# A change to a kernel

A Trainium2 kernel in raw Bass. Each change is traced through the code before it is run; then its result is given, and at the end why.

## The inputs

From the reference program:

~~~python
D_MODEL = 1024
BATCH = 1
SEQ = 1024
DEPTH = 1
CHUNK = 64
HEAD_DIM = 64
SB_HEADS = D_MODEL // 4 // HEAD_DIM
SB_WIDTH = SB_HEADS * HEAD_DIM
SB_BLOCK = 128
LRU_WIDTH = D_MODEL // 2
LRU_BLOCKS = 8
LRU_BLOCK_DIM = LRU_WIDTH // LRU_BLOCKS
LRU_C = 8.0
CONV_WIDTH = 4
SWA_HEADS = D_MODEL // 4 // HEAD_DIM
SWA_KV_HEADS = 2
SWA_GROUP = SWA_HEADS // SWA_KV_HEADS
SWA_WIDTH = SWA_HEADS * HEAD_DIM
SWA_KV_WIDTH = SWA_KV_HEADS * HEAD_DIM
WINDOW = 128
WINDOW_CHUNKS = WINDOW // CHUNK
REL_BUCKETS = 32
REL_MAX_DIST = 128
D_MIX = SB_WIDTH + LRU_WIDTH + SWA_WIDTH
D_IN = 3 * SB_WIDTH + 2 * LRU_WIDTH + SWA_WIDTH + 2 * SWA_KV_WIDTH
D_FF = 4 * D_MODEL
EPS = 1e-6
NEG_INF = -1e30
kernel_name = "hymba_style_sb_rglru_swa_encoder"
_drawn_inputs = setup_inputs
def setup_inputs(seed: int = 0) -> dict:
    key = jax.random.key(seed)
    ks = jax.random.split(key, 20)
    f32 = jnp.float32
    L = DEPTH
    def nrm(k, shape, scale):
        return jax.random.normal(k, shape, f32) * scale
    def gain(k, shape):
        return 1.0 + 0.05 * jax.random.normal(k, shape, f32)
    a0 = jax.random.uniform(ks[10], (L, LRU_WIDTH), f32, 0.9, 0.999)
    return {
        "x": jax.random.normal(ks[0], (BATCH, SEQ, D_MODEL), f32),
        "g_pre_mix": gain(ks[1], (L, D_MODEL)),
        "w_in": nrm(ks[2], (L, D_MODEL, D_IN), D_MODEL ** -0.5),
        "conv_w": nrm(ks[3], (L, CONV_WIDTH, LRU_WIDTH), CONV_WIDTH ** -0.5),
        "conv_b": nrm(ks[4], (L, LRU_WIDTH), 0.01),
        "lru_wa": nrm(ks[5], (L, LRU_BLOCKS, LRU_BLOCK_DIM, LRU_BLOCK_DIM), LRU_BLOCK_DIM ** -0.5),
        "lru_ba": nrm(ks[6], (L, LRU_WIDTH), 0.01),
        "lru_wx": nrm(ks[7], (L, LRU_BLOCKS, LRU_BLOCK_DIM, LRU_BLOCK_DIM), LRU_BLOCK_DIM ** -0.5),
        "lru_bx": nrm(ks[8], (L, LRU_WIDTH), 0.01),
        "lru_lambda": jnp.log(a0) - jnp.log1p(-a0),
        "swa_sinks": nrm(ks[9], (L, SWA_HEADS), 0.5),
        "rel_bias": nrm(ks[11], (REL_BUCKETS, SWA_HEADS), 0.5),
        "g_group": gain(ks[12], (L, D_MIX)),
        "w_out": nrm(ks[13], (L, D_MIX, D_MODEL), D_MIX ** -0.5),
        "g_post_mix": gain(ks[14], (L, D_MODEL)),
        "g_pre_mlp": gain(ks[15], (L, D_MODEL)),
        "w_ff_in": nrm(ks[16], (L, D_MODEL, D_FF), D_MODEL ** -0.5),
        "w_ff_out": nrm(ks[17], (L, D_FF, D_MODEL), D_FF ** -0.5),
        "g_post_mlp": gain(ks[18], (L, D_MODEL)),
    }
def setup_inputs(seed=0):
    import zlib
    import numpy as np
    out = dict(_drawn_inputs(seed))
    spreads = {}
    factors = {'lru_ba': 41.591, 'lru_bx': 29.392, 'swa_sinks': 200.0}
    for name, (base, spread) in spreads.items():
        noise = np.random.default_rng([zlib.crc32(name.encode()), seed]).standard_normal(out[name].shape)
        drawn = base * np.exp(spread * noise) if base else spread * noise
        out[name] = __import__('jax').numpy.asarray(drawn.astype(out[name].dtype))
    for name, factor in factors.items():
        out[name] = (out[name] * factor).astype(out[name].dtype)
    return out
~~~

## The kernel

This version passes the check below. Parts that the changes do not touch are left out, as marked.

~~~python
import math
from contextlib import ExitStack
import numpy as np
import concourse.bass as bass
from concourse import mybir
F32 = mybir.dt.float32
F32R = mybir.dt.float32r
U32 = mybir.dt.uint32
ALU = mybir.AluOpType
ACT = mybir.ActivationFunctionType
AX_X = mybir.AxisListType.X
P = 128
BANK = 512
S = 1024
D = 1024
HEAD = 64
CHUNK = 64
DFF = 4 * D
LRU_TILES = 4
EPS = 1e-6
NEG_INF = -1e30
SIGN = 0x80000000
LRU_C = 8.0
CONV_WIDTH = 4
# ... lines 25 to 27 left out
TOK = S // P
KD = D // P
HALVES = S // BANK
GRANULE = 256
IN_COLS = [768, 1024, 1280, 1536, 0, 256, 1792, 2048, 512]
N_IN = len(IN_COLS)
# ... lines 34 to 36 left out
CHUNK_FF = 1024
STAGES = 2 * DFF // CHUNK_FF
PRODUCTS = 7
P1, P2, P6, P5, P7, P3, P4 = range(PRODUCTS)
FRESH = (P1, P2, P5, P4)
A_SLOTS, B_SLOTS = 3, 4
COLUMNS = {"g_pre_mix": KD, "g_pre_mlp": KD, "g_group": KD, "conv_w": CONV_WIDTH * LRU_TILES,
           "conv_b": LRU_TILES, "lru_ba": LRU_TILES, "lru_bx": LRU_TILES, "lru_lambda": LRU_TILES}
# ... lines 45 to 54 left out
def encoder_layer(nc, x, w_in, lru_wa, lru_wx, swa_sinks, rel_bias, w_out, g_post_mix, w_ff_in,
# ... lines 56 to 58 left out
    with ExitStack() as ctx:
        K = 1024
        base = (nc.sbuf_base + 31) // 32 * 32
        ACT_AT, W_AT, STAGE_AT, Y_AT, X_AT, WORK_AT, CONST_AT = (
# ... lines 63 to 67 left out
        def const(name, width):
            t = at(name, [P, width], cursor[0])
            cursor[0] += (4 * width + 31) // 32 * 32
            return t
        def sem(name):
            return ctx.enter_context(nc.semaphore(name))
# ... lines 74 to 103 left out
        stage = at("stage", [P, 2, 1024], STAGE_AT)
# ... lines 105 to 114 left out
                      at("out_gained3", [P, 2, D], ACT_AT + 32 * K))
        work = at("work", [P, 6, S], WORK_AT)
# ... lines 117 to 123 stand in the diff
            columns_c[:, at:at + width] for at, width in zip(first, COLUMNS.values()))
        norm_x, eps_row = conv_w_c[:, 0:TOK], conv_w_c[:, TOK:2 * TOK]
# ... lines 126 to 132 stand in the diff
        sumsq_b = const("sumsq_b", TOK)
        var_b = const("var_b", TOK)
        var = const("var", 3 * TOK)
        ln_var = const("ln_var", 3 * TOK)
        rs0 = const("rs0", 3 * TOK)
        rs_t = const("rs_t", 3 * TOK)
        rstd = const("rstd", 3 * TOK)
# ... lines 140 to 147 left out
        rel_slide = work[0:CHUNK, 2, 0:4 * P].rearrange("p (h k) -> p h k", h=4)
        ps = ctx.enter_context(nc.psum_tensor("ps", [P, 8, BANK], F32))
        wt_slots = (work[:, 4, :], work[:, 5, :], rs_row)
        win_p = (work[:, 1, :], work[:, 3, :], sb_w[:, 2, :], sb_w[:, 3, :])
        win_bank = (4, 6, 0, 2)
        x_loaded = [sem(f"x_loaded{i}") for i in range(4)]
        xt_loaded = [sem(f"xt_loaded{i}") for i in range(len(XT_PARTS))]
# ... lines 155 to 160 stand in the diff
        tables_ready, flip_ready = sem("tables_ready"), sem("flip_ready")
        ident_ready = sem("ident_ready")
# ... lines 163 to 165 left out
        band_ready, band_copied = sem("band_ready"), sem("band_copied")
# ... lines 167 to 173 left out
        proj_ready, proj_copied = sem("proj_ready"), sem("proj_copied")
# ... lines 175 to 181 left out
        win_scores, win_max, win_exp, win_probs = (
            sem("win_scores"), sem("win_max"), sem("win_exp"), sem("win_probs"))
        turned_ready, turned_copied = sem("turned_ready"), sem("turned_copied")
        win_out, win_copied = sem("win_out"), sem("win_copied")
# ... lines 186 to 191 left out
        grp_sq, grp_sum, grp_var, grp_rs0, mix_hi, mix_lo = (
            sem("grp_sq"), sem("grp_sum"), sem("grp_var"), sem("grp_rs0"),
# ... lines 194 to 216 left out
        def proj_tile(g, n):
            if g < 4:
                return xr[:, 2 * g + n, :]
            if g == C_KV:
                return xr[:, 8 + n, :]
            return y[:, 2 * min(g - 4, 2) + n, :]
# ... lines 223 to 229 stand in the diff
        def w_slot(t, slot, kind):
            v = t[:, slot, :]
# ... lines 232 to 273 left out
        def slot_free(eng, g):
            if 2 <= g < N_IN + 2:
                eng.wait_ge(proj_ready, 4 * (g - 1))
            elif g >= N_IN + 2:
                eng.wait_ge(y_ready, banks_out(g - 1 - N_IN))
# ... lines 279 to 287 left out
        def win_piece(h, c=0):
            return 2 * h + c
# ... lines 290 to 293 left out
        def turned_slot(i):
            return wt_slots[i % 3]
# ... lines 296 to 306 left out
        N_PRODUCTS = PRODUCTS * STAGES
# ... lines 308 to 345 left out
        def _(sp):
            def half_granule(dst, src, piece, slot):
                if not (isinstance(piece, int) and piece < 2):
                    sp.wait_ge(w_lo_ready, piece - 1)
                sp.dma_start(dst, src).then_inc(stage_loaded[slot], 16)
            def load_in(g, w, col):
                for s in range(2):
                    half_granule(stage[:, s, :].rearrange("p (k n) -> p k n", k=4),
                                 w[BANK * s:BANK * (s + 1), bass.ds(col, GRANULE)]
                                 .rearrange("(k p) n -> p k n", p=P), 2 * g + s, s)
            def load_out(g, w, rows, col):
                for s in range(2):
# ... lines 358 to 363 stand in the diff
                sp.dma_start(xt[:, k0:k1, toks], x_turned[P * k0:P * k1, toks]
                             .rearrange("(k p) n -> p k n", p=P)).then_inc(xt_loaded[i], 16)
            def load_quarter(q):
                s, odd = divmod(q, 2)
                sp.dma_start(stage[:, s, BANK * odd:BANK * (odd + 1)]
# ... lines 369 to 371 left out
                    .then_inc(stage_loaded[s] if odd else quarter_loaded[s], 16)
# ... lines 373 to 386 left out
            sp.wait_ge(rel_copied, 1)
            sp.dma_start(rel_dram, rel_row).then_inc(rel_stored, 16)
# ... lines 389 to 396 stand in the diff
                    r = HEAD * (blk % 2)
                    sp.dma_start(gate_w[r:r + HEAD, m, blk // 2, r:r + HEAD], w[0, blk])\
                        .then_inc(gate_w_loaded, 16)
            for g in range(2, N_IN):
# ... lines 401 to 408 stand in the diff
                    .then_inc(xb_loaded[0], 16)
            sp.wait_ge(pv_done, len(UNITS))
            sp.dma_start(rs_row[:, :], g_post_mix.partition_broadcast(P)).then_inc(rows_loaded, 16)
            sp.wait_ge(mix_lo, KD)
            sp.wait_ge(grp_sq, KD)
            for i in range(4):
                sp.dma_start(work[:, i, :], x[0, P * (i + 4):P * (i + 5), :])\
                    .then_inc(xb_loaded[1], 16)
            def block_of(s, i, j):
                at_chunk = CHUNK_FF * (s // 2)
                if s % 2:
                    rows, cols = at_chunk + BANK * i, BANK * j
                    w = w_ff_out[0]
                else:
                    rows, cols = BANK * i, at_chunk + BANK * j
# ... lines 424 to 438 left out
            sp.dma_start(rs_row[:, :], g_post_mlp.partition_broadcast(P)).then_inc(rows_loaded, 16)
# ... lines 440 to 462 left out
        def _(pool):
            n = [0]
            def after(ins):
                n[0] += 1
                ins.then_inc(pool_step, 1)
                pool.wait_ge(pool_step, n[0])
# ... lines 469 to 526 left out
        def _(pe):
# ... lines 528 to 534 left out
            def first_granule(half):
                whi, wlo = w_slot(w_hi, 0, "in"), w_slot(w_lo, 0, "in")
                toks = slice(BANK * half, BANK * (half + 1))
                for k in range(KD):
                    pe.wait_ge(u_lo_ready, KD * half + k + 1)
                    if half == 0 and k % 2 == 0:
                        pe.wait_ge(w_lo_ready if k % 4 else quarter_lo, k // 4 + 1)
                    for n in range(2):
# ... lines 543 to 547 left out
                        if k == KD - 1:
                            mm.then_inc(proj_ready, 1)
            def feature_major(g, n, half):
                whi, wlo = w_slot(w_hi, g % 2, "in"), w_slot(w_lo, g % 2, "in")
                for k in range(KD):
                    cols = slice(P * n, P * (n + 1))
                    toks = slice(BANK * half, BANK * (half + 1))
                    mm = three_passes(ps[:, proj_bank(g, n, half), :],
# ... lines 556 to 558 left out
                mm.then_inc(proj_ready, 1)
            def spread_norms():
                pe.wait_ge(rstd_ready, 1)
                pe.wait_ge(tables_ready, 1)
                for i in range(TOK):
                    mm = nc.tensor.matmul(ps[:, 5 + 2 * (i // 4), P * (i % 4):P * (i % 4 + 1)],
                                          rstd[:, i:i + 1].to_broadcast([P, P]), ident[:, :],
                                          start=True, stop=True)
                mm.then_inc(rs_spread, 1)
            def token_major(slot, a_hi, a_lo, s, ks, bank, first=0, last=OUT_K - 1):
                whi, wlo = w_slot(w_hi, slot, "out"), w_slot(w_lo, slot, "out")
                for k in ks:
                    toks = slice(P * s, P * (s + 1))
                    mm = three_passes(ps[:, bank, :],
# ... lines 573 to 579 left out
            def gates(c):
                pe.wait_ge(conv_ready, c + 1)
# ... lines 582 to 588 stand in the diff
                    for half in range(HALVES):
                        mm = nc.tensor.matmul(ps[:, 4 + 2 * m + half, :], gate_w[:, m, c, :],
                                              work[:, 0, BANK * half:BANK * (half + 1)],
                                              start=True, stop=True)
                mm.then_inc(gates_ready, 1)
            def group_sums(grp, bank, squares):
                pe.wait_ge(sq_summed, grp + 1)
                for i in range(TOK):
                    mm = nc.tensor.matmul(ps[:, bank, i:i + 1], squares[:, P * i:P * (i + 1)],
# ... lines 598 to 624 stand in the diff
                if half == 0:
                    pe.wait_ge(rel_loaded, 32)
                    nc.tensor.matmul(ps[0:4, 4, 0:REL_SPAN + 1], rel_c[0:REL_BUCKETS, :], onehot_c,
                                     start=True, stop=True).then_inc(rel_summed, 1)
            for g in range(1, N_IN):
                pe.wait_ge(w_lo_ready, 2 * (g + 1))
                for half in range(HALVES):
                    for n in range(2):
# ... lines 633 to 637 left out
                        elif f >= 8:
                            pe.wait_ge(proj_copied, f - 7 if g == 2 else f - 3)
# ... lines 640 to 642 left out
                        if f == 8:
                            pe.wait_ge(proj_copied, 8)
                            pe.wait_ge(rel_back, 16)
                            nc.tensor.matmul(ps[:, 5, :], flip, work[0:CHUNK, 2, 0:4 * P],
                                             start=True, stop=True).then_inc(band_ready, 1)
                        if 4 * g + 2 * half + n in GATES_AFTER:
# ... lines 649 to 655 stand in the diff
            def turn_v(part):
                if part == 0:
                    pe.wait_ge(cv_copied, 2)
                for i in range(4 * part, 4 * part + 4):
                    if part and i % 2 == 0:
                        pe.wait_ge(v_copied, i // 2 - 1)
                    for a in range(2):
                        mm = nc.tensor.transpose(ps[:, 4 + i // 2 % 2, 256 * (i % 2) + P * a:
                                                    256 * (i % 2) + P * (a + 1)],
                                                 sv_t[a][:, P * i:P * (i + 1)], ident[:, :])
                mm.then_inc(v_turned, 1)
            def turn_cv():
                for i in range(TOK):
                    if i % 4 == 0:
                        pe.wait_ge(turned_copied, i // 4 + 1)
                    mm = nc.tensor.transpose(ps[:, 4 + i // 4, P * (i % 4):P * (i % 4 + 1)],
                                             cv_t[:, P * i:P * (i + 1)], ident[:, :])
                mm.then_inc(cv_turned, 1)
            def turn(i, c, n_blocks):
                for b in range(n_blocks):
                    mm = nc.tensor.transpose(ps[:, piece_bank(i), P * b:P * (b + 1)],
                                             c[:, P * b:P * (b + 1)], ident[:, :])
                mm.then_inc(turned_ready, 1)
            def window_turn(h):
                pe.wait_ge(win_probs, h + 1)
                for c in range(2):
                    i = win_piece(h, c)
                    if h == 2:
                        pe.wait_ge(v_copied, 4)
# ... lines 685 to 708 stand in the diff
                if u == 0:
                    pe.wait_ge(win_max, 4)
                else:
                    pe.wait_ge(left_ready, 2 * u)
                    pe.wait_ge(beta_ready, 2 * u)
                    if u == SPREAD_UNIT:
                        pe.wait_ge(grp_var, 2)
                for c in range(pieces(2 * u)):
                    cols = slice(BANK * c, min(BANK * (c + 1), keys(2 * u)))
                    for a in range(2):
                        rows = slice(HEAD * a, HEAD * (a + 1))
                        mm = nc.tensor.matmul(ps[:, 2 * a + c, 0:cols.stop - cols.start],
                                              sq_t[p][rows, P * t:P * (t + 1)],
                                              sk_t[p][rows, cols], start=True, stop=True)
                mm.then_inc(z_ready, 1)
            def head_turn(n):
                pe.wait_ge(w_ready, n + 1)
                for c in range(pieces(n)):
                    i = piece(n, c)
                    pe.wait_ge(turned_copied, i - 1)
                    stop = min(BANK * (c + 1), keys(n))
                    turn(i, sb_w[:, n % 4, BANK * c:stop], (stop - BANK * c) // P)
            def weighted(u):
# ... lines 732 to 734 left out
                pe.wait_ge(turned_copied, piece(2 * u + 2))
# ... lines 736 to 739 left out
                for j in range(t + 1):
                    for a in range(2):
                        mm = nc.tensor.matmul(
# ... lines 743 to 746 left out
                mm.then_inc(pv_done, 1)
            def recurrent_out(n, ks=range(OUT_K)):
                g, s = divmod(n, TOK)
                if s == 0 and ks[0] == 0:
                    pe.wait_ge(w_lo_ready, 2 * (N_IN + g + 1))
                if ks[0]:
                    pass
                elif n == 0:
                    pe.wait_ge(mix_lo, 4)
                    pe.wait_ge(turned_copied, 4)
                elif n < N_EARLY:
                    pe.wait_ge(row_copied, n)
                elif n == N_EARLY:
                    pe.wait_ge(row_copied, N_EARLY)
                else:
                    pe.wait_ge(turned_copied, piece(HEADS))
                mm = token_major((N_IN + g) % 2, f_hi, f_lo, s, ks, bank_out(n))
# ... lines 764 to 773 stand in the diff
            window_out(0, 1)
            turn_v(1)
            scores(0)
# ... lines 777 to 800 left out
            def turn_hidden_inputs(ts):
                for t in ts:
                    half, k = divmod(t, KD)
                    pe.wait_ge(hn_ready, 4 * (half + 1))
                    if t < 4:
                        pe.wait_ge(grp_var, 3)
# ... lines 807 to 814 left out
                    mm.then_inc(xt_ready, 1)
            for e, (s, g) in enumerate(OUT_ORDER):
# ... lines 817 to 819 left out
                if s == 0:
                    pe.wait_ge(w_lo_ready, 2 * (N_IN + g + 1))
                for i, k in enumerate((2, 0)):
# ... lines 823 to 825 left out
                    token_major((N_IN + g) % 2, act_hi, act_lo, s, (k, k + 1), bank_out(n + i),
                                first=k, last=k + 1).then_inc(y_ready, 1)
# ... lines 828 to 843 left out
            def product(s, i):
                n = PRODUCTS * s + i
                last = n == N_PRODUCTS - 1
                for kk in range(2):
# ... lines 848 to 858 left out
                    for k in range(2):
                        for t in range(4):
# ... lines 861 to 865 left out
                            if kk == 1 and k == 1 and t % 2:
                                mm.then_inc(product_done, 1)
                    if kk == 0:
                        mm.then_inc(half_done, 1)
                if last:
                    for t in range(4):
                        for kk in range(2):
                            for k in range(2):
                                mm = half_product(s, n, kk, k, t, i in FRESH)
                        mm.then_inc(product_done, 1)
# ... lines 876 to 882 left out
            for i, bank in BY_TENSOR.items():
# ... lines 884 to 889 left out
                for c in range(2):
                    mm = nc.tensor.matmul(ps[:, bank + c, :], rstd_diag[:, i, :],
                                          out_gained[0][:, i, BANK * c:BANK * (c + 1)],
                                          start=False, stop=True)
                mm.then_inc(sums_in_banks, 1)
        @block.scalar
        def _(act):
            n_step = [0]
            def after(ins):
                n_step[0] += 1
                ins.then_inc(act_step, 1)
                act.wait_ge(act_step, n_step[0])
            def round_weights(s, slot):
                nc.scalar.copy(w_hi[:, slot, 1024 * s:1024 * (s + 1)], stage[:, s, :])\
                    .then_inc(w_hi_ready, 1)
# ... lines 905 to 911 stand in the diff
                if n_squares[0]:
                    act.wait_ge(sumsq_ready, n_squares[0])
                n_squares[0] += 1
                nc.scalar.activation(junk, y[:, i, :] if rows is None else rows, ACT.Square,
                                     accum_out=sumsq[:, i:i + 1]).then_inc(sumsq_ready, 1)
            def first_rsqrt(cols, used):
# ... lines 918 to 921 left out
                after(nc.scalar.activation(ln_var[:, cols], sumsq[:, cols], ACT.Ln,
                                           scale=1.0 / D, bias=eps_c[:, :]))
                nc.scalar.activation(rs0[:, cols], ln_var[:, cols], ACT.Exp, scale=-0.5)\
                    .then_inc(rs0_ready, 1)
            def spread_copy():
                act.wait_ge(rs_spread, 1)
                for half in range(2):
                    ins = nc.scalar.copy(rs_row[:, BANK * half:BANK * (half + 1)],
                                         ps[:, 5 + 2 * half, :])
                ins.then_inc(rs_row_ready, 1)
            def group_rsqrt(grp):
                cols = slice(TOK * grp, TOK * (grp + 1))
                act.wait_ge(grp_var, grp + 1)
# ... lines 935 to 937 left out
            def round_inputs(part):
                half, k0, k1 = XT_PARTS[part]
                toks = slice(BANK * half, BANK * (half + 1))
                act.wait_ge(xt_loaded[part], 16)
                for k in range(k0, k1):
                    nc.scalar.activation(act_hi[:, k, toks], xt[:, k, toks], ACT.Copy,
                                         scale=g_pre_mix_c[:, k:k + 1]).then_inc(u_hi_ready, 1)
            def round_quarter(q):
                s, odd = divmod(q, 2)
                act.wait_ge(stage_loaded[s] if odd else quarter_loaded[s], 16)
# ... lines 948 to 961 left out
            nc.scalar.copy(rel_row, ps[0:4, 4, 0:REL_SPAN + 1]).then_inc(rel_copied, 1)
# ... lines 963 to 966 left out
            nc.scalar.activation(lam_t[:, :], lam_t[:, :], ACT.Ln, bias=1.0).then_inc(lam_ln, 1)
# ... lines 968 to 974 left out
            def recurrent(c):
                a, b, cc, dd, poly = (work[:, 0, :], xr[:, c, :], work[:, 1, :], work[:, 2, :],
                                      work[:, 4, :])
                act.wait_ge(gates_ready, c + 1)
                nc.scalar.activation(b, ps[:, 4:6, :], ACT.Sigmoid,
                                     bias=ba_c[:, c:c + 1]).then_inc(gate_sig, 1)
# ... lines 981 to 987 stand in the diff
                act.wait_ge(gelu_poly, c + 1)
                nc.scalar.activation(poly, poly, ACT.Sigmoid, scale=GELU_C).then_inc(gelu_sig, 1)
                act.wait_ge(gate_sig, 2 * c + 2)
                nc.scalar.activation(dd, b, ACT.Tanh, scale=decay_c[:, c:c + 1])\
# ... lines 992 to 997 left out
            def round_recurrent(k):
                nc.scalar.activation(f_hi[:, k, :], o_t[2 + k], ACT.Copy,
                                     scale=g_group_c[:, 2 + k:3 + k]).then_inc(mix_hi, 1)
# ... lines 1001 to 1007 stand in the diff
                if g == N_IN - 1:
                    act.wait_ge(lru_done, LRU_TILES)
                    for c in range(LRU_TILES):
                        nc.scalar.activation(work[:, c, :], o_t[2 + c], ACT.Square)\
# ... lines 1012 to 1017 left out
            def window_value_copies():
                act.wait_ge(cv_turned, 1)
                for b in range(2):
                    nc.scalar.copy(cvtok[:, 4 * b:4 * b + 4, :], ps[:, 4 + b, :]).then_inc(cv_copied, 1)
            def window_exp(h):
                act.wait_ge(win_max, h + 1)
                for i in range(TOK):
                    own = win_p[h][:, P * i:P * (i + 1)]
                    ins = nc.scalar.activation(own, own, ACT.Exp,
                                               bias=m_row[:, TOK * h + i:TOK * h + i + 1],
                                               accum_out=den[:, TOK * h + i:TOK * h + i + 1])
# ... lines 1029 to 1035 stand in the diff
                if n == 0:
                    act.wait_ge(grp_rstd, 1)
                dst = (y_early if s < 4 else y)[:, s, BANK * g:BANK * (g + 1)]
                nc.scalar.activation(dst, ps[:, bank_out(n), :], ACT.Copy,
                                     scale=rstd[:, s:s + 1]).then_inc(row_copied, 1)
            def window_copies(h):
                if h == 3:
                    act.wait_ge(win_out, 2)
                for c in range(2):
# ... lines 1045 to 1053 stand in the diff
                act.wait_ge(z_ready, u + 1)
                z = ps[:, 2 * a:2 * a + 2, :].rearrange("p b n -> p (b n)")[:, 0:keys(n)]
                if n >= 3:
                    act.wait_ge(w_ready, n - 2)
                nc.scalar.activation(sb_r[n % 3][:, 0:keys(n)], z, ACT.Sigmoid, scale=-1.0)\
                    .then_inc(left_ready, 1)
                if n >= 2:
                    act.wait_ge(turned_ready, win_piece(n + 1) if n < 4 else piece(n - 3))
                nc.scalar.activation(sb_w[:, n % 4, 0:keys(n)], z, ACT.Sigmoid)\
                    .then_inc(beta_ready, 1)
            def turned_copies(n):
                if n == 0 or n == 1:
                    act.wait_ge(win_out, 2 + 2 * n)
                elif n >= 3:
                    act.wait_ge(pv_done, (n - 3) // 2 + 1)
                for c in range(pieces(n)):
                    stop = min(BANK * (c + 1), keys(n))
                    act.wait_ge(turned_ready, piece(n, c) + 1)
                    nc.scalar.copy(turned_slot(n + 4)[:, BANK * c:stop],
                                   ps[:, piece_bank(piece(n, c)), 0:stop - BANK * c])\
                        .then_inc(turned_copied, 1)
            def round_group(k, at_k):
                nc.scalar.activation(act_hi[:, at_k, :], o_t[k], ACT.Copy,
                                     scale=g_group_c[:, k:k + 1]).then_inc(mix_hi, 1)
# ... lines 1078 to 1314 left out
        def _(dve):
            n_step = [0]
            def after(ins):
                n_step[0] += 1
                ins.then_inc(dve_step, 1)
                dve.wait_ge(dve_step, n_step[0])
# ... lines 1321 to 1342 left out
            def group_variance(grp, bank):
                cols = slice(TOK * grp, TOK * (grp + 1))
                dve.wait_ge(grp_sum, grp + 1)
                nc.vector.tensor_scalar(var[:, cols], ps[:, bank, 0:TOK],
                                        1.0 / (P * len(GROUPS[grp])), EPS, ALU.mult, ALU.add)\
                    .then_inc(grp_var, 1)
            def group_rsqrt(grp):
                dve.wait_ge(grp_rs0, grp + 1)
                newton(slice(TOK * grp, TOK * (grp + 1))).then_inc(grp_rstd, 1)
# ... lines 1352 to 1361 left out
            def rest_quarter(q):
# ... lines 1363 to 1365 left out
                nc.vector.tensor_tensor(w_lo[:, 0, cols], stage[:, s, BANK * odd:BANK * (odd + 1)],
                                        w_hi[:, 0, cols].bitcast(F32), ALU.subtract)\
                    .then_inc(w_lo_ready if odd else quarter_lo, 1)
# ... lines 1369 to 1383 left out
            after(nc.vector.tensor_scalar(neg_decay_c[:, :], decay_c[:, :], -LRU_C, None, ALU.mult))
            nc.vector.tensor_scalar(decay_c[:, :], decay_c[:, :], LRU_C, None,
                                    ALU.mult).then_inc(lam_done, 1)
            rsqrt(slice(0, TOK), 1)
            dve.wait_ge(rs_row_ready, 1)
            def convolution(c):
# ... lines 1390 to 1396 stand in the diff
                    return conv_w_c[:, LRU_TILES * w + c:LRU_TILES * w + c + 1]
                ins = nc.vector.tensor_scalar(a, r, tap(CONV_WIDTH - 1), conv_b_c[:, c:c + 1],
                                              ALU.mult, ALU.add)
                for lag in range(1, CONV_WIDTH):
                    after(ins)
                    ins = nc.vector.scalar_tensor_tensor(
                        out=a[:, lag:], in0=r[:, 0:S - lag], scalar=tap(CONV_WIDTH - 1 - lag),
                        in1=a[:, lag:], op0=ALU.mult, op1=ALU.add)
                ins.then_inc(conv_ready, 1)
# ... lines 1406 to 1414 left out
            def recurrent_scan(c):
# ... lines 1416 to 1422 left out
                after(nc.vector.tensor_tensor_scan(a, b, dd, 0.0, ALU.mult, ALU.add))
                dve.wait_ge(gelu_used, c + 1)
                nc.vector.tensor_tensor(gate, gate, a, ALU.mult).then_inc(lru_done, 1)
            def copy_scaled(g, half, n):
                dve.wait_ge(proj_ready, 4 * g + 2 * half + n + 1)
                toks = slice(BANK * half, BANK * (half + 1))
                src = ps[:, proj_bank(g, n, half), :]
                scale = SCALE if g in (4, CQ) else 1.0
                if g != CQ:
# ... lines 1432 to 1439 stand in the diff
                                                         op1=ALU.mult)
                ins.then_inc(proj_copied, 1)
            def rest_group(n, k, hi, lo, at_k):
                dve.wait_ge(mix_hi, n + 1)
                nc.vector.scalar_tensor_tensor(
                    out=lo[:, at_k, :], in0=o_t[k], scalar=g_group_c[:, k:k + 1],
# ... lines 1446 to 1449 left out
            def shift_v():
                dve.wait_ge(cv_copied, 2)
                nc.vector.memset(cvshift[0:CHUNK, 0, :], 0.0).then_inc(cv_shifted, 1)
# ... lines 1453 to 1456 left out
            def value_copies(part):
                dve.wait_ge(v_turned, part + 1)
                for b in range(2):
                    nc.vector.tensor_copy(vtok[:, 4 * part + 2 * b:4 * part + 2 * b + 2, :],
                                          ps[:, 4 + b, :].rearrange("p (i n) -> p i n", i=2))\
                        .then_inc(v_copied, 1)
            def window_max(h):
# ... lines 1464 to 1487 stand in the diff
                d = den[:, TOK * h:TOK * (h + 1)]
                dve.wait_ge(win_exp, 2 * h + 2)
                after(nc.vector.tensor_tensor(d, d, sink_e[:, TOK * h:TOK * (h + 1)], ALU.add))
                after(nc.vector.reciprocal(d, d))
                nc.vector.tensor_tensor(s, s, d.unsqueeze(2).to_broadcast([P, TOK, P]),
# ... lines 1493 to 1518 left out
            def backward(t, first, n):
                last = t[:, first + n - 1:first + n]
# ... lines 1521 to 1767 left out
            def final_tile(i):
                nc.vector.scalar_tensor_tensor(out=y[:, i, :], in0=out_gained[i // 2][:, i % 2, :],
                                               scalar=rstd[:, i:i + 1],
                                               in1=h_back[i // 4][:, i % 4, :],
                                               op0=ALU.mult, op1=ALU.add).then_inc(out_ready, 1)
# ... lines 1773 to 1824 left out
                summed_gained(i)
                final(i)
# ... lines 1827 to 1833 stand in the diff
def kernel(**inputs):
    import concourse.bacc as bacc
# ... lines 1836 to 1838 left out
    more = laid_out(inputs)
# ... lines 1840 to 1848 left out
~~~

## The check

Each version is built for the chip and then run in the instruction-level simulator with its race detector on. The run must end, and the outputs must be finite and agree with the reference within bounds. A version can fail by a data race, a semaphore race, a deadlock, NaN or inf, wrong values, a read of memory that it has not written, or a refusal by the build. The simulator fills memory that was never written with NaN and refuses most reads of bytes that still belong to an earlier tile.

## Change 1, to the kernel above

~~~diff
--- before.py
+++ after.py
@@ -117,7 +117,7 @@
         ident = const("ident", P)
         ones = const("ones", 1)
         rs_row = const("rs_row", S)
-        bias_band = const("bias_band", 4 * P)
+        bias_band = const("bias_band", 2 * P)
         columns_c = const("columns_c", sum(COLUMNS.values()))
         first = [sum(list(COLUMNS.values())[:i]) for i in range(len(COLUMNS))]
         g_pre_mix_c, g_pre_mlp_c, g_group_c, conv_w_c, conv_b_c, ba_c, bx_c, lam_c = (
@@ -126,7 +126,7 @@
         lru_cols = const("lru_cols", 3 * LRU_TILES)
         lam_t, decay_c, neg_decay_c = (
             lru_cols[:, LRU_TILES * i:LRU_TILES * (i + 1)] for i in range(3))
-        sink_c = const("sink_c", 4)
+        sink_c = const("sink_c", 2)
         rel_c = const("rel_c", 4)
         eps_c = const("eps_c", 1)
         sumsq = const("sumsq", TOK)
@@ -155,6 +155,7 @@
         columns_loaded, rel_loaded, sinks_loaded = (
             sem("columns_loaded"), sem("rel_loaded"), sem("sinks_loaded"))
         stage_loaded = [sem(f"stage_loaded{i}") for i in range(2)]
+        window_w_loaded = sem("window_w_loaded")
         w_hi_ready, w_lo_ready = sem("w_hi_ready"), sem("w_lo_ready")
         quarter_loaded = [sem(f"quarter_loaded{i}") for i in range(2)]
         quarter_hi, quarter_lo = sem("quarter_hi"), sem("quarter_lo")
@@ -223,7 +224,7 @@
         sq_t = [y[:, 0, :], y[:, 1, :]]
         sk_t = [y[:, 2, :], y[:, 3, :]]
         sv_t = [y[:, 4, :], y[:, 5, :]]
-        cq_t = [y[:, 6, :], y[:, 7, :]]
+        cq_t = y[:, 6:8, :]
         ck_t, cv_t = xr[:, 8, :], xr[:, 9, :]
         o_t = [work[:, 0, :], work[:, 1, :], *[xr[:, 4 + c, :] for c in range(LRU_TILES)],
                work[:, 2, :], work[:, 3, :]]
@@ -358,6 +359,17 @@
                     half_granule(stage[:, s, :].rearrange("p (k n) -> p k n", k=2),
                                  w[bass.ds(rows[s], 2 * P), col:col + BANK]
                                  .rearrange("(k p) n -> p k n", p=P), 2 * g + s, s)
+            def load_out_by_group(g, w, col):
+                half_granule(stage[:, 0, :].rearrange("p (k n) -> p k n", k=2),
+                             w[0:2 * P, col:col + BANK].rearrange("(k p) n -> p k n", p=P),
+                             2 * g, 0)
+                sp.wait_ge(w_lo_ready, 2 * g)
+                for kv in range(2):
+                    sp.dma_start(stage[HEAD * kv:HEAD * (kv + 1), 1, :]
+                                 .rearrange("p (k n) -> p k n", k=2),
+                                 w[P * (6 + kv):P * (7 + kv), col:col + BANK]
+                                 .rearrange("(k p) n -> p k n", p=HEAD))\
+                        .then_inc(window_w_loaded, 16)
             def load_turned(i):
                 half, k0, k1 = XT_PARTS[i]
                 toks = slice(BANK * half, BANK * (half + 1))
@@ -389,8 +401,10 @@
             sp.wait_ge(rel_stored, 16)
             sliding = bass.AP(rel_dram.tensor, 0, [[1, CHUNK], [REL_SPAN + 1, 4], [1, P]])
             sp.dma_start(rel_slide, sliding).then_inc(rel_back, 16)
-            sp.dma_start(sink_c[:, :], swa_sinks.partition_broadcast(P))\
-                .then_inc(sinks_loaded, 16)
+            for a in range(2):
+                sp.dma_start(sink_c[HEAD * a:HEAD * (a + 1), :],
+                             bass.AP(swa_sinks.tensor, a, [[0, HEAD], [2, 2]]))\
+                    .then_inc(sinks_loaded, 16)
             sp.wait_ge(gate_w_zero, 1)
             for m, w in enumerate((lru_wa, lru_wx)):
                 for blk in range(2 * LRU_TILES):
@@ -401,8 +415,8 @@
                 load_in(g, w_in[0], IN_COLS[g])
             for n in range(2):
                 load_out(N_IN + n, w_out[0], (2 * P, 4 * P), 512 * n)
-            load_out(N_IN + 2, w_out[0], (0, 6 * P), 0)
-            load_out(N_IN + 3, w_out[0], (0, 6 * P), 512)
+            load_out_by_group(N_IN + 2, w_out[0], 0)
+            load_out_by_group(N_IN + 3, w_out[0], 512)
             sp.wait_ge(turned_ready, piece(HEADS))
             for i in range(4):
                 sp.dma_start(x_again[:, i, :], x[0, P * i:P * (i + 1), :])\
@@ -582,7 +596,7 @@
                 if c == 0:
                     pe.wait_ge(proj_copied, 8)
                     pe.wait_ge(gate_w_loaded, 16 * 16)
-                    pe.wait_ge(band_copied, 1)
+                    pe.wait_ge(band_copied, 2)
                 else:
                     pe.wait_ge(gate_sig, 2 * c)
                 for m in range(2):
@@ -598,27 +612,24 @@
                                           ones[:, :], start=i == 0, stop=True,
                                           skip_group_check=True)
                 mm.then_inc(grp_sum, 1)
-            def window_scores(h):
-                kv, qt = h // 2, cq_t[h % 2]
-                rows = slice(HEAD * kv, HEAD * (kv + 1))
-                b = win_bank[h]
-                if h < 2:
+            def window_scores(part):
+                if part == 0:
                     pe.wait_ge(proj_copied, 4 * (C_KV + 1))
                     pe.wait_ge(gate_sig, 2 * LRU_TILES)
-                elif h == 2:
-                    pe.wait_ge(proj_copied, 4 * N_IN - 1)
-                    pe.wait_ge(grp_var, 1)
                 else:
                     pe.wait_ge(proj_copied, 4 * N_IN)
-                for c in range(2 * TOK):
-                    i, e = divmod(c, 2)
+                    pe.wait_ge(grp_var, 1)
+                for i in range(TOK):
+                    c = TOK * part + i
                     lo = max(0, CHUNK * (c - 1))
                     off = P - min(P, CHUNK * (c + 1) - lo)
-                    mm = nc.tensor.matmul(
-                        ps[CHUNK * e:CHUNK * (e + 1), b + i // 4,
-                           P * (i % 4) + off:P * (i % 4 + 1)],
-                        qt[rows, CHUNK * c:CHUNK * (c + 1)], ck_t[rows, lo:CHUNK * (c + 1)],
-                        start=True, stop=True)
+                    for kv in range(2):
+                        rows = slice(HEAD * kv, HEAD * (kv + 1))
+                        mm = nc.tensor.matmul(
+                            ps[:, win_bank[2 * part + kv] + i // 4,
+                               P * (i % 4) + off:P * (i % 4 + 1)],
+                            cq_t[rows, :, CHUNK * c:CHUNK * (c + 1)],
+                            ck_t[rows, lo:CHUNK * (c + 1)], start=True, stop=True)
                 mm.then_inc(win_scores, 1)
             for half in range(HALVES):
                 first_granule(half)
@@ -649,7 +660,6 @@
                             gates(GATES_AFTER.index(4 * g + 2 * half + n))
                         if f == 4 * N_IN - 4:
                             window_scores(0)
-                            window_scores(1)
                         if f == 4 * N_IN - 2:
                             pe.wait_ge(proj_copied, 4 * N_IN - 3)
                             group_sums(0, 0, work[:, 0, :])
@@ -685,24 +695,23 @@
                     elif h == 3:
                         pe.wait_ge(turned_copied, i - 1)
                     turn(i, win_p[h][:, BANK * c:BANK * (c + 1)], 4)
-            def window_out(kv, half):
-                n = 2 * kv + half
-                pe.wait_ge(turned_copied, win_piece(2 * kv + 1, half) + 1)
+            def window_out(part, half):
+                n = 2 * part + half
+                pe.wait_ge(turned_copied, win_piece(2 * part + 1, half) + 1)
                 if n == 0:
                     pe.wait_ge(cv_shifted, 3)
                     pe.wait_ge(turned_copied, 4)
                 else:
                     pe.wait_ge(win_copied, n)
-                for c in range(TOK * half, TOK * (half + 1)):
-                    i, e = divmod(c, 2)
+                for j in range(4):
+                    i, e = divmod(4 * n + j, 2)
                     v = cvtok if e else cvshift
-                    for a in range(2):
-                        at_query = slice(P * i + CHUNK * e, P * i + CHUNK * (e + 1))
-                        mm = nc.tensor.matmul(
-                            ps[HEAD * a:HEAD * (a + 1), 6,
-                               P * (i % 4) + CHUNK * e:P * (i % 4) + CHUNK * (e + 1)],
-                            v[:, i, HEAD * kv:HEAD * (kv + 1)],
-                            turned_slot(2 * kv + a)[:, at_query], start=True, stop=True)
+                    at_chunk = slice(P * (4 * half + j), P * (4 * half + j + 1))
+                    for kv in range(2):
+                        rows = slice(HEAD * kv, HEAD * (kv + 1))
+                        mm = nc.tensor.matmul(ps[rows, 6, P * j:P * (j + 1)], v[:, i, rows],
+                                              turned_slot(2 * part + kv)[:, at_chunk],
+                                              start=True, stop=True)
                 mm.then_inc(win_out, 1)
             def scores(u):
                 p, t = UNITS[u]
@@ -764,10 +773,9 @@
                 if ks[-1] == OUT_K - 1:
                     mm.then_inc(y_ready, 1)
             window_turn(0)
-            window_scores(2)
+            window_scores(1)
             window_turn(1)
             turn_cv()
-            window_scores(3)
             turn_v(0)
             window_out(0, 0)
             recurrent_out(0)
@@ -905,7 +913,10 @@
             def split_hi(g, slot):
                 slot_free(act, g)
                 for s in range(2):
-                    act.wait_ge(stage_loaded[s], 16 * (g + 1))
+                    if s and g >= N_IN + 2:
+                        act.wait_ge(window_w_loaded, 32 * (g - N_IN - 1))
+                    else:
+                        act.wait_ge(stage_loaded[s], 16 * (g + 1))
                     round_weights(s, slot)
             n_squares = [0]
             def squares(i, junk, rows=None):
@@ -981,7 +992,7 @@
                 if c:
                     act.wait_ge(lru_done, c)
                 else:
-                    act.wait_ge(band_copied, 1)
+                    act.wait_ge(band_copied, 2)
                     act.wait_ge(lam_done, 1)
                 nc.scalar.activation(cc, ps[:, 6:8, :], ACT.Sigmoid,
                                      bias=bx_c[:, c:c + 1]).then_inc(gate_sig, 1)
@@ -1001,7 +1012,11 @@
             for g in range(N_IN):
                 if g == 2:
                     act.wait_ge(band_ready, 1)
-                    nc.scalar.copy(bias_band[:, :], ps[:, 5, :]).then_inc(band_copied, 1)
+                    by_head = ps[:, 5, :].rearrange("p (v a k) -> p v a k", v=2, a=2)
+                    for a in range(2):
+                        rows = slice(HEAD * a, HEAD * (a + 1))
+                        nc.scalar.copy(bias_band[rows, :].rearrange("p (v k) -> p v k", v=2),
+                                       by_head[rows, :, a, :]).then_inc(band_copied, 1)
                 for c in range(LRU_TILES):
                     if GATES_AFTER[c] // 4 == g:
                         recurrent(c)
@@ -1029,7 +1044,7 @@
                 ins.then_inc(win_exp, 1)
                 nc.scalar.activation(sink_e[:, TOK * h:TOK * (h + 1)],
                                      m_row[:, TOK * h:TOK * (h + 1)], ACT.Exp,
-                                     bias=sink_c[:, h:h + 1]).then_inc(win_exp, 1)
+                                     bias=sink_c[:, h % 2:h % 2 + 1]).then_inc(win_exp, 1)
             def recurrent_row(n):
                 g, s = divmod(n, TOK)
                 act.wait_ge(y_ready, n + 1)
@@ -1045,9 +1060,12 @@
                     act.wait_ge(turned_ready, win_piece(h, c) + 1)
                     nc.scalar.copy(turned_slot(h)[:, BANK * c:BANK * (c + 1)],
                                    ps[:, piece_bank(win_piece(h, c)), :]).then_inc(turned_copied, 1)
-            def window_output(kv, half):
-                act.wait_ge(win_out, 2 * kv + half + 1)
-                nc.scalar.copy(o_t[6 + kv][:, BANK * half:BANK * (half + 1)], ps[:, 6, :])\
+            def window_output(part, half):
+                n = 2 * part + half
+                act.wait_ge(win_out, n + 1)
+                nc.scalar.copy(work[:, 2:4, 2 * P * n:2 * P * (n + 1)]
+                               .rearrange("p a (c q) -> p a c q", q=CHUNK),
+                               ps[:, 6, :].rearrange("p (c a q) -> p a c q", a=2, q=CHUNK))\
                     .then_inc(win_copied, 1)
             def weights(n):
                 u, a = divmod(n, 2)
@@ -1390,7 +1408,7 @@
                 a, r = work[:, 0, :], xr[:, c, :]
                 dve.wait_ge(proj_copied, tile_copied(c // 2, c % 2))
                 if c == 0:
-                    dve.wait_ge(band_copied, 1)
+                    dve.wait_ge(band_copied, 2)
                 else:
                     dve.wait_ge(lru_done, c)
                 def tap(w):
@@ -1432,8 +1450,8 @@
                     parts = [(proj_tile(g, n)[:, toks], slice(0, P))]
                 else:
                     rows = slice(HEAD * n, HEAD * (n + 1))
-                    parts = [(cq_t[0][rows, toks], slice(0, HEAD)),
-                             (cq_t[1][rows, toks], slice(HEAD, P))]
+                    parts = [(cq_t[rows, 0, toks], slice(0, HEAD)),
+                             (cq_t[rows, 1, toks], slice(HEAD, P))]
                 for dst, rows in parts:
                     ins = nc.vector.scalar_tensor_tensor(out=dst, in0=src[rows, :], scalar=scale,
                                                          in1=rs_row[rows, toks], op0=ALU.mult,
@@ -1464,24 +1482,24 @@
                 b = win_bank[h]
                 s = win_p[h].rearrange("p (i k) -> p i k", k=P)
                 m = m_row[:, TOK * h:TOK * (h + 1)]
-                dve.wait_ge(win_scores, h + 1)
+                dve.wait_ge(win_scores, h // 2 + 1)
                 if h == 0:
-                    dve.wait_ge(sinks_loaded, 16)
+                    dve.wait_ge(sinks_loaded, 32)
                     dve.wait_ge(sq_summed, 1)
-                band = bias_band[:, P * h:P * (h + 1)].unsqueeze(1)
+                band = bias_band[:, P * (h % 2):P * (h % 2 + 1)].unsqueeze(1)
                 scores = ps[:, b:b + 2, :].rearrange("p b n -> p (b n)")\
                     .rearrange("p (i k) -> p i k", k=P)
                 if h == 0:
-                    dve.wait_ge(band_copied, 1)
-                nc.vector.memset(s[0:CHUNK, 0, 0:CHUNK], NEG_INF)
-                nc.vector.tensor_tensor(s[0:CHUNK, 0, CHUNK:P], scores[0:CHUNK, 0, CHUNK:P],
-                                        band[0:CHUNK, 0, CHUNK:P], ALU.add)
-                nc.vector.tensor_tensor(s[CHUNK:P, 0, :], scores[CHUNK:P, 0, :],
-                                        band[CHUNK:P, 0, :], ALU.add)
-                after(nc.vector.tensor_tensor(s[:, 1:, :], scores[:, 1:, :],
-                                              band.to_broadcast([P, TOK - 1, P]), ALU.add))
+                    dve.wait_ge(band_copied, 2)
+                first = int(h < 2)
+                if first:
+                    nc.vector.memset(s[:, 0, 0:CHUNK], NEG_INF)
+                    nc.vector.tensor_tensor(s[:, 0, CHUNK:P], scores[:, 0, CHUNK:P],
+                                            band[:, 0, CHUNK:P], ALU.add)
+                after(nc.vector.tensor_tensor(s[:, first:, :], scores[:, first:, :],
+                                              band.to_broadcast([P, TOK - first, P]), ALU.add))
                 after(nc.vector.tensor_reduce(m, s, AX_X, ALU.max))
-                nc.vector.tensor_scalar(m, m, sink_c[:, h:h + 1], -1.0, ALU.max, ALU.mult)\
+                nc.vector.tensor_scalar(m, m, sink_c[:, h % 2:h % 2 + 1], -1.0, ALU.max, ALU.mult)\
                     .then_inc(win_max, 1)
             def window_norm(h):
                 s = win_p[h].rearrange("p (i k) -> p i k", k=P)
@@ -1827,7 +1845,13 @@
 INPUTS = ["x", "w_in", "lru_wa", "lru_wx", "swa_sinks", "rel_bias", "w_out", "g_post_mix", "w_ff_in",
           "w_ff_out", "g_post_mlp"]
 def laid_out(inputs):
-    by_partition = [np.asarray(inputs[name])[0].reshape(-1, P).T for name in COLUMNS]
+    def in_tiles(name):
+        v = np.asarray(inputs[name])[0].reshape(-1, P)
+        if name == "g_group":
+            last = v[-2:].reshape(2, 2, HEAD).transpose(1, 0, 2).reshape(2, P)
+            v = np.concatenate([v[:-2], last])
+        return v.T
+    by_partition = [in_tiles(name) for name in COLUMNS]
     return {"onehot": bucket_onehot(),
             "x_turned": np.ascontiguousarray(np.asarray(inputs["x"])[0].T),
             "columns": np.ascontiguousarray(np.concatenate(by_partition, axis=1))}
~~~

### Trace

1. Hunks in order.
 - `bias_band` goes from 4P to 2P columns and `sink_c` from 4 to 2. `window_w_loaded` is a new semaphore.
 - `cq_t` becomes the view `y[:, 6:8, :]`.
 - `load_out_by_group` fills stage half 1 with two 64-partition DMAs. The sinks come by two DMAs.
 - `band_copied` waits rise to 2.
 - `window_scores(part)` replaces the per-head call, on banks 4-7 and 0-3. Its calls move. `window_out` is recut on bank 6.
 - `split_hi` picks its semaphore by granule. The band copy is done twice. The `sink_c` index becomes `h % 2`. `window_output` writes `work[:, 2:4]`.
 - `copy_scaled` destinations are rewritten, `window_max` is recut, and `g_group` is permuted on the host.

2. Constants. Both allocations shrink or stay within their 32-byte padding, so no space question arises. The new band layout is partition 64a+q, column block v. Bank 5 holds heads in order h = 2v+a, and `by_head[rows, :, a, :]` is [64, 2, 128], equal to the destination. The old code used the same band for partitions 0-63 and 64-127, as chunk e=0 and e=1, each with its own chunk-relative keys. Rows 64-127 therefore hold the same q pattern as rows 0-63, and head a=1 may take them.

3. `band_copied` now reaches 2. `gates(0)`, `recurrent(0)`, `convolution(0)` and `window_max(0)` all wait for 2. Bank 5 is overwritten by `gates(0)` only after both ScalarE reads. No printed wait still asks for 1.

4. Sinks. DMA a reads offset a, steps `[[0, 64],[2, 2]]`: a=0 gives heads 0 and 2, a=1 gives heads 1 and 3. Column kv at partition 64a+q is head 2kv+a, as wanted. Two increments of 16 meet `wait_ge(sinks_loaded, 32)`, the full sum. The last dimension steps two elements; the Trainium skill's DMA page says such a form lowers to one descriptor per element, which is only slow, and 128 elements per DMA is far below 65,535 per engine. Later ScalarE use follows `win_max`.

5. Scores, by hand. Slot 2*part+kv holds local chunks i=0..7.
 - Part 0, i=0: c=0, lo=0, off=64. Stationary `cq_t[rows, :, 0:64]` is [64, 2, 64], 128 columns ordered a*64+q. Moving operand: 64 keys. Output columns 64:128.
 - Middle, part 0, i=5: c=5, lo=256, keys 256:384, off=0, banks 5 and 7.
 - Last, part 1, i=7: c=15, keys 896:1024, banks 1 and 3.
 Does the two-dimensional free pattern fit a stationary operand? The SBUF page encodes an operand by dim 0 plus element steps along the partition, and this is such a pattern. Whether the builder wants a flat one is not printed.

6. Row tiles 0-63 and 64-127 now alternate. The PSUM page warns that different row tiles may not write one bank at once. For one i, kv=0 writes bank 4 or 5 and kv=1 writes 6 or 7; part 1 uses 0/1 against 2/3. kv=0 and kv=1 never share a bank, and this closes.

7. Bank ownership. Part 0 waits `proj_copied` 32 and all eight `gate_sig`, freeing 4-7. Part 1 waits `proj_copied` 36 and `grp_var` 1, which frees banks 0-3 and covers the group sum in bank 0. Could the stronger wait, 36 where slot 2 formerly needed 35, form a cycle? All four last projections have been issued by PE before this call, and the copy needs only them. A cycle would need VectorE to wait, before its copy 36, for work behind this call, as `window_max(2)` does. That call order is left out.

8. `win_scores` reaches 1 and 2; `h // 2 + 1` gives 1,1,2,2. Each increment rides on the last matmul of both slots, and matmuls complete in order. In `window_max`, slots 0 and 1 memset columns 0:64 of chunk 0 for all partitions, add 64:128, then chunks 1-7. The unwritten PSUM columns 0:64 are never read. Slots 2 and 3 start at chunk 8, which has a full 128 keys, so `first=0` is right. The reduce waits for the final add; the VectorE queue is FIFO and the earlier writes precede it. m, den and sink_e still have 8 columns per slot.

9. Turning gives keys by (a,q) per chunk. `window_out`: n=0 covers chunks 0-3, n=1 4-7, n=3 12-15. For n=3, j=3: i=7, e=1, `cvtok[:, 7]` holds keys 896-1023; local block 7 of slots 2 and 3. For j=2, e=0, `cvshift[:, 7]` holds keys 832-959. Both match the score windows. Waits 3 and 4, then 4, 7, 8 cover the copied pieces of both slots. Slot 3 overwrites slot 0's turned buffer only after `win_out` 2, when part 0 has been used.

10. `window_output` writes token range 256n of both `work` rows 2 and 3. Row 3 is `win_p[1]`. Is it overwritten while PE still turns it? `window_out(0, 0)` waits `turned_copied` 4, so pieces 2 and 3, the whole of `win_p[1]`, have been transposed and copied; ScalarE then waits `win_out` 1. The early write into row 3 is ordered. Source (c a q) and destination (a c q) are both [128, 2, 4, 64], with c=4. Bank 6 is rewritten only after `win_copied` n.

11. One consequence: `o_t[6]` was complete at `win_copied` 2 and is now complete at 4. The calls that square and round it are left out. The printed output projection reaches these tiles only in `OUT_ORDER`, late in the kernel.

12. Weights. Tile 6+a, partition 64kv+d, is now feature 128kv+64a+d. The DMA reads row 128(6+kv)+64k+p into partition 64kv+p, block k=a: equal. Host gain: [kv, a, d] transposed to [a, kv, d]: equal. The group variance covers both tiles, so permutation is harmless there.

13. Stage reuse. For g=11, half 0 waits `w_lo_ready` 21 and half 1 waits 22, the same as `piece - 1`. ScalarE waits 32; g=12 waits 64. The second pair is issued after `w_lo_ready` 24, which follows the consumption of the first pair, so the increments of the two granules cannot mix. `stage_loaded[0]` still counts 16(g+1). Later readers of `stage_loaded[1]` are not printed.

14. `copy_scaled`: for n, source rows 0-63 are head 2n into index 0 and rows 64-127 head 2n+1 into index 1, at partitions 64n. These are the bytes the old list named.

15. Weighing. Layout, counts and bank ownership agree end to end. The riskiest new access is the write into `work[:, 3]`, closed by `pe.wait_ge(turned_copied, 4)`. What remains is the builder's view of the stationary pattern and the strided sink DMA, and the unseen calls on `o_t[6]`. No printed line produces a failure, so a pass is expected.

Verdict before the run: it passes the check (chance of passing: 80 in 100).

### Result

The version was refused by the build.

~~~text
ValueError: Your last dimension for in_swa_sinks ap.ap=[[0, 64], [2, 2]] isn't contiguous! This results in O(n) DMAs for 1 element each. Fix or silence with `dma_start(..., allow_slow_non_contiguous=True)` or `with nc.allow_non_contiguous_dma(reason=...)`, which add [1, 1] padding
  line 1870, in kernel: encoder_layer(nc, *args, out)
  line 346, in encoder_layer: @block.sync
  line 405, in _: sp.dma_start(sink_c[HEAD * a:HEAD * (a + 1), :],
~~~

## Trying a fix

The build stops in `encoder_layer` at the sink load: the source pattern `[[0, 64], [2, 2]]` on `in_swa_sinks` has a last dimension of two elements, two apart, and here `dma_start` refuses a last dimension that is not contiguous. Change 1 brought it in with `bass.AP(swa_sinks.tensor, a, [[0, HEAD], [2, 2]])`, to put heads a and 2+a side by side in the two columns of `sink_c`. Step 4 of the trace took the form as merely slow. A repair has to deliver those heads to partitions 64a to 64a+63 through a contiguous run. Reading three elements from offset a gives heads a, a+1, a+2, so columns 0 and 2 hold the wanted pair. `sink_c` then needs three columns, and both readers need index `2 * (h % 2)`. Allowing the slow form would only silence the check. The other new DMA, in `load_out_by_group`, ends in 512 contiguous columns.

~~~diff
--- before.py
+++ after.py
@@ -127,5 +127,5 @@
         lam_t, decay_c, neg_decay_c = (
             lru_cols[:, LRU_TILES * i:LRU_TILES * (i + 1)] for i in range(3))
-        sink_c = const("sink_c", 2)
+        sink_c = const("sink_c", 3)
         rel_c = const("rel_c", 4)
         eps_c = const("eps_c", 1)
@@ -404,5 +404,5 @@
             for a in range(2):
                 sp.dma_start(sink_c[HEAD * a:HEAD * (a + 1), :],
-                             bass.AP(swa_sinks.tensor, a, [[0, HEAD], [2, 2]]))\
+                             bass.AP(swa_sinks.tensor, a, [[0, HEAD], [1, 3]]))\
                     .then_inc(sinks_loaded, 16)
             sp.wait_ge(gate_w_zero, 1)
@@ -1045,5 +1045,6 @@
                 nc.scalar.activation(sink_e[:, TOK * h:TOK * (h + 1)],
                                      m_row[:, TOK * h:TOK * (h + 1)], ACT.Exp,
-                                     bias=sink_c[:, h % 2:h % 2 + 1]).then_inc(win_exp, 1)
+                                     bias=sink_c[:, 2 * (h % 2):2 * (h % 2) + 1])\
+                    .then_inc(win_exp, 1)
             def recurrent_row(n):
                 g, s = divmod(n, TOK)
@@ -1500,5 +1501,6 @@
                                               band.to_broadcast([P, TOK - first, P]), ALU.add))
                 after(nc.vector.tensor_reduce(m, s, AX_X, ALU.max))
-                nc.vector.tensor_scalar(m, m, sink_c[:, h % 2:h % 2 + 1], -1.0, ALU.max, ALU.mult)\
+                nc.vector.tensor_scalar(m, m, sink_c[:, 2 * (h % 2):2 * (h % 2) + 1], -1.0,
+                                        ALU.max, ALU.mult)\
                     .then_inc(win_max, 1)
             def window_norm(h):
~~~

Both sources now end in a contiguous run of three, elements 0 to 2 and 1 to 3, inside the four sinks. Two DMAs still give 32, and three columns take 12 bytes, inside the same 32-byte slot. Every column is written; column 1 is unread. The refusal came before the PE code was built, so it may hide one over the stationary pattern `cq_t[rows, :, ...]`, or a stale count on `stage_loaded[1]` in left-out lines. A pass remains likelier. Chance of passing: 77 in 100.

The patched version was refused by the build.

~~~text
AssertionError: matmul: the stationary operand (lhsT) lowers to [[8192, 64], [1024, 2], [1, 64]], which must be a [K, M] pattern with exactly one free dimension (got 3 dims including the partition dim); slice or rearrange lhsT so its free dims merge (the compiler back end: "RHS AP can only have one free dimension")
  line 1872, in kernel: encoder_layer(nc, *args, out)
  line 540, in encoder_layer: @block.tensor
  line 662, in _: window_scores(0)
  line 628, in window_scores: mm = nc.tensor.matmul(
~~~

### A second try, on top of the first

The sink refusal is gone, so that cause was right, and a second fault that it hid now shows. In `window_scores(0)` the stationary operand `cq_t[rows, :, CHUNK * c:CHUNK * (c + 1)]` lowers to `[[8192, 64], [1024, 2], [1, 64]]`: 64 partitions, two heads 1024 elements apart, 64 queries. Here the stationary operand may have one free dimension, and a step of 1024 cannot merge with a run of 64. Change 1 set this off by joining both heads' queries. A repair can keep the order a*64+q but store each chunk's 128 columns together, at 128c+64a+q. Rows 6 and 7 of `y` form one run of 2048, so the view can be recut. `copy_scaled`, which already writes each head separately, then places its 64-query runs 128 apart. The other printed stationary, `v[:, i, rows]`, has one free dimension.

~~~diff
--- before.py
+++ after.py
@@ -225,5 +225,6 @@
         sk_t = [y[:, 2, :], y[:, 3, :]]
         sv_t = [y[:, 4, :], y[:, 5, :]]
-        cq_t = y[:, 6:8, :]
+        cq_flat = y[:, 6:8, :].rearrange("p a n -> p (a n)")
+        cq_t = cq_flat.rearrange("p (c a q) -> p c a q", a=2, q=CHUNK)
         ck_t, cv_t = xr[:, 8, :], xr[:, 9, :]
         o_t = [work[:, 0, :], work[:, 1, :], *[xr[:, 4 + c, :] for c in range(LRU_TILES)],
@@ -629,5 +630,5 @@
                             ps[:, win_bank[2 * part + kv] + i // 4,
                                P * (i % 4) + off:P * (i % 4 + 1)],
-                            cq_t[rows, :, CHUNK * c:CHUNK * (c + 1)],
+                            cq_flat[rows, P * c:P * (c + 1)],
                             ck_t[rows, lo:CHUNK * (c + 1)], start=True, stop=True)
                 mm.then_inc(win_scores, 1)
@@ -1449,12 +1450,16 @@
                 scale = SCALE if g in (4, CQ) else 1.0
                 if g != CQ:
-                    parts = [(proj_tile(g, n)[:, toks], slice(0, P))]
+                    parts = [(proj_tile(g, n)[:, toks].rearrange("p (c q) -> p c q", q=CHUNK),
+                              slice(0, P))]
                 else:
                     rows = slice(HEAD * n, HEAD * (n + 1))
-                    parts = [(cq_t[rows, 0, toks], slice(0, HEAD)),
-                             (cq_t[rows, 1, toks], slice(HEAD, P))]
+                    chunks = slice(TOK * half, TOK * (half + 1))
+                    parts = [(cq_t[rows, chunks, 0, :], slice(0, HEAD)),
+                             (cq_t[rows, chunks, 1, :], slice(HEAD, P))]
                 for dst, rows in parts:
-                    ins = nc.vector.scalar_tensor_tensor(out=dst, in0=src[rows, :], scalar=scale,
-                                                         in1=rs_row[rows, toks], op0=ALU.mult,
+                    by_chunk = [v.rearrange("p (c q) -> p c q", q=CHUNK)
+                                for v in (src[rows, :], rs_row[rows, toks])]
+                    ins = nc.vector.scalar_tensor_tensor(out=dst, in0=by_chunk[0], scalar=scale,
+                                                         in1=by_chunk[1], op0=ALU.mult,
                                                          op1=ALU.mult)
                 ins.then_inc(proj_copied, 1)
~~~

The stationary operand becomes 64 partitions by one run of 128, and its columns still read a*64+q. All three tensors in `copy_scaled` are now cut into eight chunks of 64, and no count or byte total changes. Half 0 fills row 6 of `y` and half 1 row 7, before `window_scores(0)` through `proj_copied`. The risk lies in later hidden refusals and in left-out readers of `stage_loaded[1]` and `o_t[6]`. A pass is the likelier outcome. Chance of passing: 76 in 100.

The patched version passed the check.

The run confirms both repairs together, the three-element sink read and the per-chunk query layout; it was not run on a chip. The patch cures both faults for the check and keeps the joined-head product; its only addition in storage is a third sink column, inside the same 32-byte slot, and nothing reads column 1. "The other printed stationary" is too narrow: `gate_w[:, m, c, :]` and `sq_t[p][rows, P * t:P * (t + 1)]` are printed too, each with one free dimension. The worries over left-out readers of `stage_loaded[1]` and `o_t[6]` did not come true in this run.

## Why change 1 failed

Two build rules decide the case, and both come from the messages. In a raw Bass kernel like this one, a DMA's last dimension has to be contiguous unless the slow form is explicitly allowed. The Trainium skill's DMA page says that a strided last dimension lowers to one descriptor per element and advises a contiguous one. Before the change, `swa_sinks.partition_broadcast(P)` read the four sinks as one contiguous row.

The stationary operand of a matmul without `perf_mode=DoubleRow` has to lower to the partition dimension and one free dimension. Before the change each head had its own matmul, whose stationary `qt[rows, CHUNK * c:CHUNK * (c + 1)]` was a single run of 64 queries.

On a chip. The build refuses this version, so no program exists and nothing reaches a chip.

The trace in hindsight. Step 4 reached the exact line and read it wrongly. It noted that "The last dimension steps two elements", cited the descriptor rule and concluded "which is only slow". It assumed without a check that a slow form is one the builder accepts. Its values, 128 elements per DMA and 32 for the semaphore, were right. The limit of 65,535 descriptors per engine is a different rule and could not close this question.

The printed code gave a contrast. The other hand-built DMA source, `[[1, CHUNK], [REL_SPAN + 1, 4], [1, P]]`, strides its middle dimension but ends in step 1. The new source was the only printed hand-built one ending in a step of 2, so its legality needed its own test.

Step 5 asked the right second question, whether the two-dimensional free pattern fits a stationary operand, and left it open. The general encoding of an operand could not settle it, because the matmul builder sets a narrower rule. Step 14 found that the bytes were those of the old list, which says nothing of whether a matmul may read two heads of them at once.

Step 15 carried both items forward as mere remainders and ranked the write into `work[:, 3]` as the riskiest access. Both remainders turned out to be refusals, the second seen only once the first was mended. Its sentence "No printed line produces a failure" was false, since both refused lines are printed in the diff. The patched version passes with the same head order.

To carry over. When a change replaces a contiguous or broadcast DMA source with a hand-built access pattern, check that the last dimension has step 1. In a raw Bass kernel like this one, the builder refuses a strided last dimension unless it is explicitly allowed, however few elements the DMA moves. When a change joins two slices into one stationary operand, check that its free dimensions merge into one; if they do not, change the layout where the data is written.
